# A change to a kernel

A Trainium2 kernel in raw Bass. Each change is traced through the code before it is run; then its result is given, and at the end why.

## The inputs

From the reference program:

~~~python
D_MODEL = 1024
BATCH = 1
SEQ = 512
DEPTH = 2
PLE_DIM = 256
HEAD_DIM = 64
DA_HEADS = 4
DA_V = 2 * HEAD_DIM
DA_QK = DA_HEADS * 2 * HEAD_DIM
DA_WIDTH = DA_HEADS * DA_V
MLA_HEADS = 8
MLA_NOPE = 64
MLA_ROPE = 32
MLA_V = 64
MLA_Q_RANK = 256
MLA_KV_RANK = 128
MLA_WIDTH = MLA_HEADS * MLA_V
SW_HEADS = 8
SW_KV_HEADS = 2
SW_GROUP = SW_HEADS // SW_KV_HEADS
SW_WINDOW = 128
SW_WIDTH = SW_HEADS * HEAD_DIM
N_BRANCHES = 3
REL_BUCKETS = 32
REL_MAX_DIST = 128
BIAS_HEADS = DA_HEADS + SW_HEADS
Q_BLOCK = 128
ROPE_THETA = 10000.0
EPS = 1e-6
NEG = -1e30
IN_SIZES = (DA_QK, DA_QK, DA_WIDTH, DA_WIDTH,
            MLA_Q_RANK, MLA_KV_RANK, MLA_ROPE, MLA_WIDTH,
            SW_HEADS * HEAD_DIM, SW_KV_HEADS * HEAD_DIM, SW_KV_HEADS * HEAD_DIM, SW_WIDTH,
            N_BRANCHES * D_MODEL)
IN_TOTAL = sum(IN_SIZES)
N_A_LAYERS = DEPTH // 2
N_B_LAYERS = DEPTH - N_A_LAYERS
RMS_EPS = 1e-6
RET_HEADS = D_MODEL // 256
RET_QK_DIM = D_MODEL // RET_HEADS
RET_CHUNK = 128
def setup_inputs(seed=0):
    out = dict(first_inputs(seed))
    for name, value in second_inputs(seed + 1).items():
        if name != "x":
            out[name + "_2"] = value
    return out
def setup_inputs(seed=0):
    import zlib
    import numpy as np
    out = dict(_drawn_inputs(seed))
    spreads = {}
    factors = {'mla_q_norm': 3.226,
     'sw_sinks': 3.552,
     'ret_gn_gain_2': 4.827,
     'kv_norm_2': 5.278,
     'norm_mix_post_2': 4.051,
     'norm_ffn_pre_2': 3.164,
     'norm_ffn_post_2': 4.727,
     'ffn_conv_b_2': 4.657}
    for name, (base, spread) in spreads.items():
        noise = np.random.default_rng([zlib.crc32(name.encode()), seed]).standard_normal(out[name].shape)
        drawn = base * np.exp(spread * noise) if base else spread * noise
        out[name] = __import__('jax').numpy.asarray(drawn.astype(out[name].dtype))
    for name, factor in factors.items():
        out[name] = (out[name] * factor).astype(out[name].dtype)
    return out
~~~

## The kernel

This version passes the check below. Parts that the changes do not touch are left out, as marked.

~~~python
import math
from contextlib import ExitStack, contextmanager
import numpy as np
import concourse.bass as bass
from concourse import mybir
F32 = mybir.dt.float32
F32R = mybir.dt.float32r
I32 = mybir.dt.int32
ALU = mybir.AluOpType
ACT = mybir.ActivationFunctionType
P = 128
SEQ = 512
QT = SEQ // P
D = 1024
KT = D // P
DEPTH = 2
HEAD = 64
# ... lines 18 to 27 left out
RING = 2
SLOT = 12
LBANKS = 4
VBANK = 2
S0, TURN, OUTB = 4, 6, 7
# ... lines 33 to 55 left out
SEMAPHORES = (
    "loaded", "x_loaded", "scratch", "spread", "biased", "raw0", "raw1",
    "hi_done", "lo_done", "chunk_done",
    "dve_step", "act_step",
    "evicted", "part_done",
    "squared", "m_squared", "summed", "var_ready", "std_ready",
# ... lines 62 to 67 stand in the diff
    "stage_pe", "stage_act", "stage_dve",
# ... lines 69 to 75 stand in the diff
    STAGES += [f"{_s}{_l}" for _s in ("mix", "ple")]
STAGES += ["ret", "ffn0", "dil", "ffn1", "end"]
N_STAGES = len(STAGES)
# ... lines 79 to 85 left out
    def up(self, name, n=1):
        self.k[name] = self.k.get(name, 0) + n
# ... lines 88 to 90 left out
    def one(self, name):
        return self.add(name, 1)
    def at(self, name, plus=0):
        value = self.base.get(name, 0) + self.k.get(name, 0) + plus
        assert not isinstance(value, int) or value > 0, (name, value)
        return value
# ... lines 97 to 103 left out
        before, c0 = dict(self.k), self.c
# ... lines 105 to 169 left out
def two_stacks_kernel(nc, d, out):
    scratch = nc.dram_tensor("bias_vectors", (2, BHEADS, RV), F32, kind="Internal").ap()
    copies = nc.dram_tensor("bias_copies", (BHEADS, P, RV), F32, kind="Internal").ap()
    with ExitStack() as ctx:
        sems = {n: ctx.enter_context(nc.semaphore(n)) for n in SEMAPHORES}
# ... lines 175 to 185 left out
        ID = sb("ident", [P, P])
# ... lines 187 to 189 left out
        VAR = sb("var", [P, SEQ])
        TA = sb("ta", [P, SEQ])
# ... lines 192 to 197 left out
        def at(name, shape, offset, dt=F32):
            size = int(np.prod(shape[1:])) * 4
            assert offset + size <= arena_bytes, (name, offset + size, arena_bytes)
            return nc.alloc_sbuf_tensor_at(name, shape, dt, offset=base + offset)
# ... lines 202 to 223 left out
        BT = AR
# ... lines 225 to 231 left out
        MASK = at("mask", [P, SEQ], o + 21 * T1)
# ... lines 233 to 241 left out
        LAM = at("lam_in", [P, DEPTH, 4, HEAD], 11 * T1)
# ... lines 243 to 246 left out
        RY = at("ret_y", [P, QT, SEQ], 32 * T1)
        RVT = at("ret_vt", [P, QT, RET_V], 36 * T1)
        RSQ = at("ret_sq", [P, QT, SEQ], 36 * T1)
        RP = at("ret_p", [P, QT, SEQ], 40 * T1)
# ... lines 251 to 261 left out
        DO = at("dil_out", [P, KT, SEQ], 0)
# ... lines 263 to 266 left out
        DVT = [at(f"dil_vt{n}", [P, 3, QT, P], (30 + 9 * n) * T1) for n in range(2)]
        DP = [at(f"dil_p{n}", [P, 10 * P], 42 * T1 + n * 5 * P * 8) for n in range(2)]
        DPT = [at(f"dil_pt{n}", [P, SEQ], 47 * T1 + n * T1) for n in range(2)] + [VAR]
        DC = at("dil_cos", [P, SEQ], 49 * T1)
        DS = at("dil_sin", [P, SEQ], 50 * T1)
        DM = [at("dil_mask0", [P, 2 * P], 51 * T1), at("dil_mask1", [P, SEQ], 52 * T1),
              at("dil_mask2", [P, SEQ], 53 * T1)]
# ... lines 274 to 279 stand in the diff
        def gain(name, k=0):
            c = GAINS[name] + k
            return G[:, c:c + 1]
        banks = [ctx.enter_context(nc.psum_tensor(f"bank{b}", [P, SEQ], F32)) for b in range(8)]
        block = ctx.enter_context(nc.Block())
        @block.sync
        def _(sp):
            t = Tally(sp)
            for dst, src in ((G[:], d["gains"]), (COLS[:], d["columns"]), (ID[:], d["ident"]),
                             (POSI[:], d["positions"].to_broadcast([P, SEQ])), (OHF[:], d["oh_full"]),
                             (OHW[:], d["oh_window"]), (TAB[0:BUCKETS, :], d["rel_bias"]),
                             (LAM[:].rearrange("p a b c -> p (a b c)"),
                              d["da_lambda"].to_broadcast([P, DEPTH * 4 * HEAD])),
                             (MASK[:], d["masks"][:, 0, :])):
                sp.dma_start(dst, src).then_inc(sems["loaded"], t.add("loaded", 16))
            def load(w, width, i):
                slot = t.c % RING
                t.up("raw_free")
                sp.wait_ge(sems["raw_free"], t.at("raw_free"))
                src = w[i] if isinstance(i, int) else w[bass.ds(i, 1), :, :].rearrange("o p n -> p (o n)")
# ... lines 300 to 392 left out
        DAUX, DSCORES = 2, (3, 4, 5)
        def dil_bank(par, x):
            return (par + x) % 2
        def dil_width(i):
            return (key_blocks("sw", i)[1] + 2 * (i + 1)) * P
        UNITS = [(i, m) for i in range(QT) for m in range(2)]
# ... lines 399 to 401 left out
        def _(pe):
            t = Tally(pe)
            class Programs:
# ... lines 405 to 432 left out
                    pe.wait_ge(sems["lo_done"], t.at("lo_done", CREDITS["lo_done"]))
# ... lines 434 to 438 left out
                    pe.wait_ge(sems["evicted"], t.at("evicted", LBANKS - of))
# ... lines 440 to 477 left out
                    pe.wait_ge(sems["evicted"], t.at("evicted", LBANKS))
# ... lines 479 to 481 left out
                def attention(self, kind, l):
                    def s_unit(i, m):
                        kb, n = key_blocks(kind, i)
# ... lines 485 to 487 left out
                        pe.wait_ge(sems["scored"], t.at("scored"))
                        q = slice(i * P, (i + 1) * P)
                        kk = slice(kb * P, (kb + n) * P)
                        o_ = banks[S0 + m][:, 0:n * P]
# ... lines 492 to 499 left out
                        pe.wait_ge(sems["probs"], t.at("probs"))
                        t.up("pt_copied")
                        pe.wait_ge(sems["pt_copied"], t.at("pt_copied"))
                        for b in range(n):
                            ins = pe.transpose(banks[TURN][:, b * P:(b + 1) * P], SS[u % 4][:, b * P:(b + 1) * P], ID[:])
                        ins.then_inc(sems["turned"], t.one("turned"))
                    def pv_unit(n_unit, i, m, more=False):
                        kb, n = key_blocks(kind, i)
                        ahead = 1 if kind != "da" and (more or n_unit < len(UNITS) - 1) else 0
                        pe.wait_ge(sems["pt_copied"], t.at("pt_copied", CREDITS["pt_copied"] - ahead))
# ... lines 510 to 516 left out
                        ins.then_inc(sems["pv_done"], t.one("pv_done"))
# ... lines 518 to 539 left out
                            pe.wait_ge(sems["evicted"], t.at("evicted", LBANKS))
                        else:
                            pe.wait_ge(sems["evicted"], t.at("evicted", LBANKS - 1))
# ... lines 543 to 546 left out
                            pe.wait_ge(sems["evicted"], t.at("evicted", LBANKS - ahead))
# ... lines 548 to 556 left out
                            pe.wait_ge(sems["sum_used"], t.at("sum_used", CREDITS["sum_used"]))
# ... lines 558 to 562 left out
                    def body(it):
# ... lines 564 to 572 left out
                                    pe.wait_ge(sems["evicted"], t.at("evicted", LBANKS - 1))
# ... lines 574 to 577 left out
                                        pe.wait_ge(sems["sum_used"], t.at("sum_used"))
# ... lines 579 to 586 left out
                                    pe.wait_ge(sems["o_used"], t.at("o_used"))
# ... lines 588 to 590 left out
                            pe.wait_ge(sems["evicted"], t.at("evicted", LBANKS))
                            self.sums(3, 1, lambda k: TA[:])
                        else:
                            cuts = (0, 6, 9, 12, 15, 16) if kind == "mla" else (0, 6, 8, 10, 12, 14, 16)
                            for u, (i, m) in enumerate(UNITS):
# ... lines 596 to 598 left out
                                    pe.wait_ge(sems["evicted"], t.at("evicted", LBANKS - (kind == "sw")))
# ... lines 600 to 604 left out
                                if u == 0:
                                    if kind == "mla":
                                        pe.wait_ge(sems["v_token"], t.at("v_token"))
                                    pe.wait_ge(sems["o_used"], t.at("o_used"))
# ... lines 609 to 679 left out
                def retention(self):
                    t.up("operand", KT)
                    def body(h):
# ... lines 683 to 686 left out
                        def turn(j, later):
                            pe.wait_ge(sems["evicted"], t.at("evicted", LBANKS - later))
# ... lines 689 to 697 left out
                        pe.wait_ge(sems["rotated"], t.at("rotated"))
# ... lines 699 to 730 left out
                def dilated(self):
                    def tiles_of(par, x, ks, fresh=0):
# ... lines 733 to 736 left out
                        for k in ks:
                            if fresh:
                                pe.wait_ge(sems["operand"], t.at("operand", k + 1 + fresh))
                            ins = self.products(dil_bank(par, x), k, 8, hi, lo, k, k == 0, k == KT - 1)
                        if ks[-1] == KT - 1:
                            self.finish(ins)
                    def post(x, begun):
                        if x % 3 < 2:
# ... lines 745 to 748 left out
                            else:
                                pe.wait_ge(sems["rotated"], t.at("rotated"))
                            pe.matmul(banks[DAUX][:], PERM[:], (TA, TB)[x % 3][:], start=True, stop=True).then_inc(sems["swapped"], t.one("swapped"))
                            t.up("rotated")
# ... lines 753 to 758 stand in the diff
                        i, m = UNITS[u]
                        r = slice(64 * m, 64 * m + 64)
                        t.up("scored")
                        pe.wait_ge(sems["scored"], t.at("scored", CREDITS["scored"] - 1))
                        for g in range(3):
                            kb, n = key_blocks("sw" if g == 0 else "da", i)
                            ins = pe.matmul(banks[DSCORES[g]][:, 0:n * P], DQ[par][r, g, i * P:(i + 1) * P],
                                            DK[par][r, g, kb * P:(kb + n) * P], start=True, stop=True)
                        ins.then_inc(sems["s_ready"], t.one("s_ready"))
                    def t_group(u, g):
                        i, m = UNITS[u]
                        at_ = sum(key_blocks("sw" if f == 0 else "da", i)[1] for f in range(g)) * P
                        t.up("pt_copied")
                        pe.wait_ge(sems["pt_copied"], t.at("pt_copied"))
                        for b in range(key_blocks("sw" if g == 0 else "da", i)[1]):
                            ins = pe.transpose(banks[TURN][:, b * P:(b + 1) * P], DP[u % 2][:, at_ + b * P:at_ + (b + 1) * P], ID[:])
                        ins.then_inc(sems["turned"], t.one("turned"))
                    def pv_unit(par, u):
                        i, m = UNITS[u]
                        pe.wait_ge(sems["pt_copied"], t.at("pt_copied", CREDITS["pt_copied"]))
# ... lines 779 to 790 stand in the diff
                        for u in range(len(UNITS)):
                            if u + 1 < len(UNITS):
                                s_unit(par, u + 1)
                            if u == 0:
                                if more:
                                    tiles_of(nxt, 0, range(KT))
                                post(8, more)
# ... lines 798 to 813 stand in the diff
                        tiles_of(0, x, range(KT), {0: -2 * KT, 1: -KT - 1}.get(x, 0))
                        if x == 0:
                            self.prenorm(SQD)
                        if x < 8:
                            post(x, False)
                    pe.wait_ge(sems["rotated"], t.at("rotated"))
# ... lines 820 to 828 left out
        def _(act):
            t = Tally(act)
            def hi_part():
                if t.c >= len(WIDTH):
                    return
                slot, n = t.c % RING, WIDTH[t.c] * P
# ... lines 835 to 847 left out
            class Programs:
# ... lines 849 to 855 left out
                def setup(self):
                    act.dma_start(X[:], d["x_t"]).then_inc(sems["x_loaded"], t.add("x_loaded", 16))
                    act.sem_inc(sems["pt_copied"], 1)
# ... lines 859 to 861 left out
                    act.activation(SIN[:], TA[:], ACT.Sin).then_inc(sems["std_ready"], t.one("std_ready"))
# ... lines 863 to 865 left out
                    act.activation(sm(DEN, 4), sm(MX, 4), ACT.Exp).then_inc(sems["std_ready"], t.one("std_ready"))
# ... lines 867 to 884 left out
                def v_out(self, dst, bank=TURN):
                    t.up("v_turned")
                    act.wait_ge(sems["v_turned"], t.at("v_turned"))
                    act.copy(dst, banks[bank][:].rearrange("p (b k) -> p b k", b=QT)).then_inc(sems["v_token"], t.one("v_token"))
# ... lines 889 to 901 left out
                def attention(self, kind, l):
                    def e_unit(u, m):
                        _, n = key_blocks(kind, UNITS[u][0])
                        t.up("scored")
                        act.wait_ge(sems["scored"], t.at("scored", CREDITS["scored"]))
                        if kind == "sw":
                            act.activation(sm(ES + u), sm(ST + m), ACT.Exp, bias=sm(NM + u)).then_inc(sems["act_step"], t.one("act_step"))
                        act.activation(SS[u % 4][:, 0:n * P], SS[u % 4][:, 0:n * P], ACT.Exp, bias=sm(NM + u), accum_out=sm(DEN + u)).then_inc(sems["exped"], t.one("exped"))
                    def c_unit(n_unit, i):
                        _, n = key_blocks(kind, i)
                        t.up("turned")
                        act.wait_ge(sems["turned"], t.at("turned", CREDITS["turned"]))
                        t.up("pv_done")
                        act.wait_ge(sems["pv_done"], t.at("pv_done"))
                        act.copy(PT[n_unit % 2][:, 0:n * P], banks[TURN][:, 0:n * P]).then_inc(sems["pt_copied"], t.one("pt_copied"))
# ... lines 917 to 928 left out
                    def body(it):
                        more = not isinstance(it, int) or it < 3
                        t.up("o_used")
                        if kind == "da":
# ... lines 933 to 941 left out
                            act.wait_ge(sems["pv_done"], t.at("pv_done", CREDITS["pv_done"]))
                            act.wait_ge(sems["o_used"], t.at("o_used", CREDITS["o_used"]))
                            act.activation(TA[:], banks[OUTB][:], ACT.Square).then_inc(sems["squared"], t.one("squared"))
# ... lines 945 to 947 left out
                        else:
# ... lines 949 to 957 left out
                            if more and kind == "mla":
                                act.wait_ge(sems["pv_done"], t.at("pv_done", CREDITS["pv_done"] - 1))
                                self.v_out(VT[:], VBANK)
                    t.turns(4, body)
                def gates(self, l):
                    def body(it):
                        for j in range(6):
# ... lines 965 to 967 left out
                            T_ = (TA, TB)[j % 2]
                            act.activation(T_[:], T_[:], ACT.Sigmoid).then_inc(sems["gate"], t.one("gate"))
# ... lines 970 to 979 stand in the diff
                            for c in range(parts):
                                hi_part()
                            t.up("m_ready")
                            act.wait_ge(sems["m_ready"], t.at("m_ready"))
                            act.activation((TA, TB)[j][:], banks[j][:], ACT.Square).then_inc(sems["m_squared"], t.one("m_squared"))
                    t.turns(4, body)
                def ple(self, l):
# ... lines 987 to 991 left out
                    def body(it):
                        for j in range(2):
                            hi_part()
                            t.up("chunk_done")
                            act.wait_ge(sems["chunk_done"], t.at("chunk_done", CREDITS["chunk_done"]))
                            act.activation((TA, TB)[j][:], banks[2 * j][:], ACT.Sigmoid).then_inc(sems["gate"], t.one("gate"))
# ... lines 998 to 1042 left out
                    t.turns(RET_HEADS, body)
                def dilated(self):
                    def e_unit(u):
                        t.up("scored")
                        act.wait_ge(sems["scored"], t.at("scored", CREDITS["scored"]))
                        w = dil_width(UNITS[u][0])
                        act.activation(DP[u % 2][:, 0:w], DP[u % 2][:, 0:w], ACT.Exp, bias=sm(NM + u), accum_out=sm(DEN + u)).then_inc(sems["exped"], t.one("exped"))
                    def c_unit(u):
                        i, m = UNITS[u]
                        for g in range(3):
                            _, n = key_blocks("sw" if g == 0 else "da", i)
                            t.up("turned")
                            act.wait_ge(sems["turned"], t.at("turned", CREDITS["turned"]))
                            if g == 0:
                                act.wait_ge(sems["pv_done"], t.at("pv_done", CREDITS["pv_done"]))
                            act.copy(DPT[g][:, 0:n * P], banks[TURN][:, 0:n * P]).then_inc(sems["pt_copied"], t.one("pt_copied"))
                        t.up("pv_done")
                    def pair(par, more):
                        nxt = 1 - par
                        for u in range(len(UNITS)):
# ... lines 1063 to 1066 left out
                            if u == 0:
                                self.v_out(DVT[par][:, 2], DAUX)
                                if more:
                                    hi_part()
                            elif more and u % 3 == 2:
                                self.v_out(DVT[nxt][:, u // 3], DAUX)
# ... lines 1073 to 1077 left out
                    for x in range(9):
# ... lines 1079 to 1081 left out
                        if x % 3 == 2 and x < 8:
                            self.v_out(DVT[0][:, x // 3], DAUX)
# ... lines 1084 to 1092 left out
        def _(dve):
            t = Tally(dve)
            def lo_part():
                if t.c >= len(WIDTH):
                    return
                slot, n = t.c % RING, WIDTH[t.c] * P
                t.up("hi_done")
                dve.wait_ge(sems["hi_done"], t.at("hi_done"))
                dve.tensor_tensor(WL[slot][:, 0:n], RAW[slot][:, 0:n], WH[slot][:, 0:n].bitcast(F32), ALU.subtract).then_inc(sems["lo_done"], t.one("lo_done"))
# ... lines 1102 to 1104 left out
            def signal(name):
                dve.sem_inc(sems[name], 1)
                t.up(name)
            def chunk():
                t.up("chunk_done")
                dve.wait_ge(sems["chunk_done"], t.at("chunk_done", CREDITS["chunk_done"]))
            def split(hi, lo, src):
                dve.tensor_copy(hi, src).then_inc(sems["dve_step"], t.one("dve_step"))
                dve.wait_ge(sems["dve_step"], t.at("dve_step"))
                dve.tensor_tensor(lo, src, hi.bitcast(F32), ALU.subtract).then_inc(sems["dve_step"], t.one("dve_step"))
                dve.wait_ge(sems["dve_step"], t.at("dve_step"))
            def rstd(bank, n, dst=RSTD):
# ... lines 1117 to 1121 left out
                dve.reciprocal(dst[:], VAR[:]).then_inc(sems["dve_step"], t.one("dve_step"))
                dve.wait_ge(sems["dve_step"], t.at("dve_step"))
            class Programs:
                mine, stage = "stage_dve", 0
                def begin_stage(self):
                    dve.wait_ge(sems["stage_pe"], t.at("stage_pe"))
                    dve.wait_ge(sems["stage_act"], t.at("stage_act"))
                    dve.wait_ge(sems["stage_dve"], t.at("stage_dve"))
# ... lines 1130 to 1136 stand in the diff
                    t.up("loaded", 144)
                    dve.wait_ge(sems["loaded"], t.at("loaded"))
                    dve.memset(TAB[BUCKETS:BUCKETS + 1, :], 1.0).then_inc(sems["operand"], t.one("operand"))
                    dve.wait_ge(sems["operand"], t.at("operand"))
                    dve.tensor_copy(ANG[:], POSI[:]).then_inc(sems["dve_step"], t.one("dve_step"))
                    dve.wait_ge(sems["dve_step"], t.at("dve_step"))
                    dve.tensor_scalar(ANG[:], ANG[:], COLS[:, 0:1], None, ALU.mult).then_inc(sems["dve_step"], t.one("dve_step"))
                    dve.wait_ge(sems["dve_step"], t.at("dve_step"))
                    dve.tensor_scalar(TC[:], ANG[:], 1.0 / (2 * math.pi), None, ALU.mult).then_inc(sems["dve_step"], t.one("dve_step"))
                    dve.wait_ge(sems["dve_step"], t.at("dve_step"))
                    dve.tensor_scalar(TC[:], TC[:], MAGIC, None, ALU.add).then_inc(sems["dve_step"], t.one("dve_step"))
                    dve.wait_ge(sems["dve_step"], t.at("dve_step"))
                    dve.tensor_scalar(TC[:], TC[:], -MAGIC, None, ALU.add).then_inc(sems["dve_step"], t.one("dve_step"))
                    dve.wait_ge(sems["dve_step"], t.at("dve_step"))
                    for part in (TWO_PI_A, TWO_PI_B, TWO_PI_C):
                        dve.scalar_tensor_tensor(ANG[:], TC[:], -part, ANG[:], ALU.mult, ALU.add).then_inc(sems["dve_step"], t.one("dve_step"))
                        dve.wait_ge(sems["dve_step"], t.at("dve_step"))
                    dve.tensor_scalar(TB[:], ANG[:], math.pi / 2, None, ALU.add).then_inc(sems["dve_step"], t.one("dve_step"))
                    dve.wait_ge(sems["dve_step"], t.at("dve_step"))
                    dve.tensor_scalar(TC[:], TB[:], math.pi, -2 * math.pi, ALU.is_gt, ALU.mult).then_inc(sems["dve_step"], t.one("dve_step"))
                    dve.wait_ge(sems["dve_step"], t.at("dve_step"))
                    dve.tensor_tensor(TB[:], TB[:], TC[:], ALU.add).then_inc(sems["dve_step"], t.one("dve_step"))
                    dve.wait_ge(sems["dve_step"], t.at("dve_step"))
                    dve.tensor_scalar(TB[:], TB[:], 3.1415925, -3.1415925, ALU.min, ALU.max).then_inc(sems["dve_step"], t.one("dve_step"))
                    dve.wait_ge(sems["dve_step"], t.at("dve_step"))
                    dve.tensor_scalar(TA[:], ANG[:], 3.1415925, -3.1415925, ALU.min, ALU.max).then_inc(sems["var_ready"], t.one("var_ready"))
                    t.up("std_ready", 2)
                    dve.wait_ge(sems["std_ready"], t.at("std_ready"))
                    dve.tensor_scalar(SIN[:], SIN[:], COLS[:, 1:2], None, ALU.mult).then_inc(sems["dve_step"], t.one("dve_step"))
                    dve.wait_ge(sems["dve_step"], t.at("dve_step"))
                    for l in range(DEPTH):
                        for a in range(2):
                            ins = dve.tensor_tensor_reduce(TC[:, 0:HEAD], LAM[:, l, 2 * a, :], LAM[:, l, 2 * a + 1, :], 1.0, 0.0,
# ... lines 1170 to 1173 left out
                                ins.then_inc(sems["dve_step"], t.one("dve_step"))
                                dve.wait_ge(sems["dve_step"], t.at("dve_step"))
                    t.up("std_ready")
                    dve.wait_ge(sems["std_ready"], t.at("std_ready"))
                    for l in range(DEPTH):
                        dve.tensor_tensor(sm(LAMC + l), sm(DEN + 2 * l + 1), sm(DEN + 2 * l), ALU.subtract).then_inc(sems["dve_step"], t.one("dve_step"))
                        dve.wait_ge(sems["dve_step"], t.at("dve_step"))
                        dve.tensor_scalar(sm(LAMC + l), sm(LAMC + l), -LAM_INIT[l], None, ALU.add).then_inc(sems["dve_step"], t.one("dve_step"))
                        dve.wait_ge(sems["dve_step"], t.at("dve_step"))
                        dve.tensor_scalar(sm(SUBG + l), gain(f"subln{l}"), 1.0 - LAM_INIT[l], None, ALU.mult).then_inc(sems["dve_step"], t.one("dve_step"))
                        dve.wait_ge(sems["dve_step"], t.at("dve_step"))
# ... lines 1185 to 1187 left out
                        dve.tensor_copy(dst[:, 0:RV // 2], banks[2 * n][0:BHEADS, 0:RV // 2]).then_inc(sems["dve_step"], t.one("dve_step"))
                        dve.wait_ge(sems["dve_step"], t.at("dve_step"))
# ... lines 1190 to 1208 left out
                            dve.tensor_tensor(m[:, k, :], m[:, k, :], RSTD[:], ALU.mult).then_inc(sems["dve_step"], t.one("dve_step"))
                        if 0 < k <= KT:
                            dve.wait_ge(sems["dve_step"], t.at("dve_step", -1 if k < KT else 0))
# ... lines 1212 to 1215 left out
                def latents(self, l):
# ... lines 1217 to 1223 left out
                            dve.scalar_tensor_tensor(TC[:], LQ[:, k + a, :], gain(name, a), RSTD2[:], ALU.mult, ALU.mult).then_inc(sems["dve_step"], t.one("dve_step"))
                            dve.wait_ge(sems["dve_step"], t.at("dve_step"))
                            split(hi[:, a, :], lo[:, a, :], TC[:])
                    for j, dst in enumerate((LQ[:, 0, :], LQ[:, 1, :], LQ[:, 2, :], TA[:], TB[:], CK[:], VF[:])):
# ... lines 1228 to 1231 left out
                        dve.tensor_tensor(dst, banks[j % LBANKS][:], RSTD[:], ALU.mult).then_inc(sems["evicted"], t.one("evicted"))
                        dve.wait_ge(sems["evicted"], t.at("evicted", CREDITS["evicted"]))
# ... lines 1234 to 1240 left out
                    dve.tensor_tensor(TA[:], TA[:], COS[:], ALU.mult).then_inc(sems["dve_step"], t.one("dve_step"))
# ... lines 1242 to 1244 left out
                    dve.tensor_tensor(KR[:], TA[:], TB[:], ALU.add).then_inc(sems["dve_step"], t.one("dve_step"))
# ... lines 1246 to 1251 left out
                def attention(self, kind, l):
                    scale = float((HEAD + ROPE) ** -0.5) if kind == "mla" else float(HEAD ** -0.5)
                    branch = ("da", "mla", "sw").index(kind)
                    def u1(u):
# ... lines 1256 to 1260 left out
                        if kind == "da":
                            if m == 0:
                                t.up("turned")
                            dve.wait_ge(sems["turned"], t.at("turned", CREDITS["turned"] - 2))
# ... lines 1265 to 1267 left out
                        if kind == "sw":
                            bias = BT[:, (m + 1) * 2 * P - w:(m + 1) * 2 * P]
                        else:
                            bias = (BT if kind == "da" else MASK)[:, SEQ - w:SEQ]
                        passed()
                        dve.tensor_tensor_reduce(SS[u % 4][:, 0:w], banks[S0 + m][:, 0:w], bias, 1.0, LOWEST, ALU.add, ALU.max, sm(MX + u)).then_inc(sems["dve_step"], t.one("dve_step"))
# ... lines 1274 to 1278 left out
                        ins.then_inc(sems["scored"], t.one("scored"))
                    def u2(u):
                        i, m = UNITS[u]
                        w = key_blocks(kind, i)[1] * P
                        t.up("exped")
                        dve.wait_ge(sems["exped"], t.at("exped"))
                        if kind == "sw":
                            dve.tensor_tensor(sm(DEN + u), sm(DEN + u), sm(ES + u), ALU.add).then_inc(sems["dve_step"], t.one("dve_step"))
                            dve.wait_ge(sems["dve_step"], t.at("dve_step"))
                        dve.reciprocal(sm(RC1 + u), sm(DEN + u)).then_inc(sems["dve_step"], t.one("dve_step"))
                        dve.wait_ge(sems["dve_step"], t.at("dve_step"))
                        S_ = SS[u % 4][:, 0:w]
                        if kind != "da":
                            dve.tensor_scalar(S_, S_, sm(RC1 + u), None, ALU.mult).then_inc(sems["probs"], t.one("probs"))
                        elif m == 1:
                            dve.tensor_scalar(S_, S_, sm(RC1 + u), sm(LAMC + l), ALU.mult, ALU.mult).then_inc(sems["dve_step"], t.one("dve_step"))
                            dve.wait_ge(sems["dve_step"], t.at("dve_step"))
                            F_ = SS[(u - 1) % 4][:, 0:w]
                            dve.scalar_tensor_tensor(F_, F_, sm(RC1 + u - 1), S_, ALU.mult, ALU.add).then_inc(sems["probs"], t.one("probs"))
# ... lines 1298 to 1480 left out
                def ple(self, l):
# ... lines 1482 to 1489 left out
                    def body(it):
                        for j in range(2):
# ... lines 1492 to 1497 left out
                            dve.wait_ge(sems["evicted"], t.at("evicted", CREDITS["evicted"]))
# ... lines 1499 to 1502 left out
                def ffn_up(self, l):
# ... lines 1504 to 1507 left out
                    def body(it):
                        for j in range(2):
# ... lines 1510 to 1517 left out
                            dve.wait_ge(sems["evicted"], t.at("evicted", CREDITS["evicted"]))
# ... lines 1519 to 1525 left out
                            dve.tensor_tensor(TA[:], banks[2 * j + 1][:], RSTD[:], ALU.mult).then_inc(sems["evicted"], t.one("evicted"))
                            dve.wait_ge(sems["evicted"], t.at("evicted", CREDITS["evicted"]))
                            t.up("gate")
                            dve.wait_ge(sems["gate"], t.at("gate"))
                            dve.tensor_tensor(TA[:], TA[:], GL[j][:], ALU.mult).then_inc(sems["dve_step"], t.one("dve_step"))
# ... lines 1531 to 1535 left out
                def retention(self):
# ... lines 1537 to 1539 left out
                    def body(h):
                        for dst, b in ((RQ, 0), (RK, 2)):
                            for a in range(2):
# ... lines 1543 to 1546 left out
                                dve.tensor_tensor((TA, TB)[a][:], banks[b + a][:], RSTD[:], ALU.mult).then_inc(sems["evicted"], t.one("evicted"))
                                dve.wait_ge(sems["evicted"], t.at("evicted", CREDITS["evicted"]))
                            dve.tensor_tensor(dst[:, 0, :], TA[:], RC[:], ALU.mult).then_inc(sems["dve_step"], t.one("dve_step"))
# ... lines 1550 to 1552 left out
                            dve.tensor_tensor(dst[:, 0, :], dst[:, 0, :], TC[:], ALU.subtract).then_inc(sems["rotated"], t.one("rotated"))
                            dve.wait_ge(sems["rotated"], t.at("rotated"))
                            dve.tensor_tensor(dst[:, 1, :], TB[:], RC[:], ALU.mult).then_inc(sems["dve_step"], t.one("dve_step"))
                            dve.wait_ge(sems["dve_step"], t.at("dve_step"))
                            dve.tensor_tensor(TC[:], TA[:], RS[:], ALU.mult).then_inc(sems["dve_step"], t.one("dve_step"))
                            dve.wait_ge(sems["dve_step"], t.at("dve_step"))
                            dve.tensor_tensor(dst[:, 1, :], dst[:, 1, :], TC[:], ALU.add).then_inc(sems["rotated"], t.one("rotated"))
                            dve.wait_ge(sems["rotated"], t.at("rotated"))
# ... lines 1561 to 1573 left out
                        def gate_tile(e):
                            chunk()
                            dve.tensor_tensor(RP[:, e, :], banks[e][:], RSTD[:], ALU.mult).then_inc(sems["evicted"], t.one("evicted"))
                            dve.wait_ge(sems["evicted"], t.at("evicted", CREDITS["evicted"]))
# ... lines 1578 to 1605 left out
                def dilated(self):
# ... lines 1607 to 1610 left out
                    def evict(par, x):
                        chunk()
                        g, bank = x // 3, banks[dil_bank(par, x)]
                        if x % 3 == 0:
                            dve.scalar_tensor_tensor(TA[:], bank[:], float(HEAD ** -0.5), RSTD[:], ALU.mult, ALU.mult).then_inc(sems["evicted"], t.one("evicted"))
                        else:
                            dve.tensor_tensor((TB if x % 3 == 1 else DF)[:], bank[:], RSTD[:], ALU.mult).then_inc(sems["evicted"], t.one("evicted"))
                        dve.wait_ge(sems["evicted"], t.at("evicted", CREDITS["evicted"]))
                        if x % 3 < 2:
                            signal("operand")
                            dst, T_ = ((DQ, TA), (DK, TB))[x % 3]
                            dve.tensor_tensor(dst[par][:, g, :], T_[:], DC[:], ALU.mult).then_inc(sems["dve_step"], t.one("dve_step"))
                    def rotate(par, x):
                        dst = ((DQ, DK)[x % 3])[par][:, x // 3, :]
                        t.up("swapped")
                        dve.wait_ge(sems["swapped"], t.at("swapped"))
                        dve.tensor_tensor(TC[:], banks[DAUX][:], DS[:], ALU.mult).then_inc(sems["dve_step"], t.one("dve_step"))
                        dve.wait_ge(sems["dve_step"], t.at("dve_step"))
                        dve.tensor_tensor(dst, dst, TC[:], ALU.add).then_inc(sems["rotated"], t.one("rotated"))
                    def u1(u):
# ... lines 1631 to 1633 left out
                        if u >= 2:
                            t.up("turned", 3)
                            dve.wait_ge(sems["turned"], t.at("turned", CREDITS["turned"]))
                        at_ = 0
                        for g in range(3):
# ... lines 1639 to 1641 left out
                            dve.tensor_tensor_reduce(DP[u % 2][:, at_:at_ + w], banks[DSCORES[g]][:, 0:w],
                                    DM[g][:, full - w:full], 1.0, LOWEST, ALU.add, ALU.max, sm((MX, RC1, ES)[g] + u)).then_inc(sems["dve_step"], t.one("dve_step"))
                            dve.wait_ge(sems["dve_step"], t.at("dve_step"))
                            at_ += w
                        dve.tensor_tensor(sm(MX + u), sm(MX + u), sm(RC1 + u), ALU.max).then_inc(sems["dve_step"], t.one("dve_step"))
                        dve.wait_ge(sems["dve_step"], t.at("dve_step"))
# ... lines 1648 to 1660 stand in the diff
                            if u + 1 < len(UNITS):
                                u1(u + 1)
                            if more:
                                lo_part()
                                if u == 0:
                                    evict(nxt, 0)
# ... lines 1667 to 1684 stand in the diff
                            rstd(OUTB, D)
                        evict(0, x)
# ... lines 1687 to 1693 stand in the diff
                    t.turns(KT // 2, body)
            e = Programs()
# ... lines 1696 to 1714 left out
def lay_out(a):
# ... lines 1716 to 1719 left out
    sw_cols = [np.concatenate([np.arange(HEAD) + HEAD * h for h in (n, 4 + n)]) for n in range(4)]
# ... lines 1721 to 1797 left out
~~~

## The check

Each version is built for the chip and then run in the instruction-level simulator with its race detector on. The run must end, and the outputs must be finite and agree with the reference within bounds. A version can fail by a data race, a semaphore race, a deadlock, NaN or inf, wrong values, a read of memory that it has not written, or a refusal by the build. The simulator fills memory that was never written with NaN and refuses most reads of bytes that still belong to an earlier tile. The race detector takes semaphore waits and drains, with what follows from them, as order. Queue order serves between TensorE's matmuls and transposes, except in the row-tile case below; on another engine it does not order a compute instruction's write after an earlier compute instruction's read, whatever the distance. It also counts as data races, when nothing orders them, two engines on one PSUM bank and 32-partition quadrant, reads included; two matmuls from different row tiles of one tiling mode into one bank and quadrant; and two Pool instructions in which different Q7 cores both read or both write the same 16 partitions, the cores being counted from each operand's start partition. A wait on an engine's compute instruction covers its earlier compute instructions. Most reads of SBUF or PSUM bytes last written under another tensor's name are refused, padding included.

## Change 1, to the kernel above

~~~diff
--- before.py
+++ after.py
@@ -62,6 +62,7 @@
     "operand",
     "operand_hi", "m_ready", "x_ready",
     "made",
+    "o_scaled", "o_turned", "o_placed",
     "s_ready", "scored", "exped", "probs", "turned", "pt_copied", "pv_done", "o_used", "sum_used",
     "v_turned", "v_token", "z_ready", "gate_in", "gate", "swapped", "rotated", "y_copied", "centred",
     "small",
@@ -69,7 +70,7 @@
     "stage_loads", "stored", "waits_passed",
 )
 CREDITS = {"chunk_done": RING, "lo_done": RING, "evicted": LBANKS, "scored": 2, "turned": 4,
-           "pt_copied": 1, "pv_done": 2, "o_used": 1, "sum_used": 1}
+           "pt_copied": 1, "pv_done": 2, "o_used": 1, "o_placed": 1, "sum_used": 1}
 ALIASES = {"slot_free": "chunk_done", "raw_free": "lo_done"}
 STAGES = ["setup"]
 for _l in range(DEPTH):
@@ -274,6 +275,7 @@
         SQD = at("dil_sq", [P, KT, SEQ], 33 * T1)
         PERM = at("perm_sb", [P, P], 51 * T1 + T1 // 2)
         DF = RSTD2
+        OT = TA
         MX, NM, DEN, ES, RC1, SINK, ST, NST, LAMC, SUBG = 0, 8, 16, 24, 32, 40, 48, 50, 56, 58
         def sm(c, n=1):
             return SM[:, c:c + n]
@@ -753,6 +755,8 @@
                         else:
                             pe.wait_ge(sems["evicted"], t.at("evicted", LBANKS - begun))
                             pe.wait_ge(sems["rotated"], t.at("rotated"))
+                            if x == 8:
+                                pe.wait_ge(sems["o_placed"], t.at("o_placed", 1))
                             self.turn_v(DF, DAUX)
                             t.up("v_token")
                     def s_unit(par, u):
@@ -779,12 +783,12 @@
                         if u == 0:
                             t.up("o_used")
                             pe.wait_ge(sems["o_used"], t.at("o_used"))
-                        r = slice(64 * m, 64 * m + 64)
+                        o_ = slice(i * P + 64 * m, i * P + 64 * m + 64)
                         for g in range(3):
                             kb, n = key_blocks("sw" if g == 0 else "da", i)
                             for b in range(n):
-                                ins = pe.matmul(banks[OUTB][r, i * P:(i + 1) * P], DVT[par][:, g, kb + b, 64 * m:64 * m + 64],
-                                                DPT[g][:, b * P:(b + 1) * P], start=(g + b == 0), stop=(g == 2 and b == n - 1))
+                                ins = pe.matmul(banks[OUTB][:, o_], DPT[g][:, b * P:(b + 1) * P],
+                                                DVT[par][:, g, kb + b, 64 * m:64 * m + 64], start=(g + b == 0), stop=(g == 2 and b == n - 1))
                         ins.then_inc(sems["pv_done"], t.one("pv_done"))
                     def pair(par, more):
                         nxt = 1 - par
@@ -798,16 +802,22 @@
                             if more:
                                 tiles_of(nxt, u + 1, range(0, 3))
                                 post(u, True)
-                            t.up("probs")
-                            pe.wait_ge(sems["probs"], t.at("probs"))
+                            t.up("exped")
+                            pe.wait_ge(sems["exped"], t.at("exped"))
                             for g, ks in enumerate((range(3, 5), range(5, 7), range(7, 8))):
                                 t_group(u, g)
                                 if more:
                                     tiles_of(nxt, u + 1, ks)
                             pv_unit(par, u)
+                        pe.wait_ge(sems["rotated"], t.at("rotated"))
                         if more:
-                            pe.wait_ge(sems["rotated"], t.at("rotated"))
                             s_unit(nxt, 0)
+                        t.up("o_scaled")
+                        pe.wait_ge(sems["o_scaled"], t.at("o_scaled"))
+                        for b in range(QT):
+                            ins = pe.transpose(banks[DAUX][:, b * P:(b + 1) * P], OT[:, b * P:(b + 1) * P], ID[:])
+                        ins.then_inc(sems["o_turned"], t.one("o_turned"))
+                        t.up("o_placed")
                     self.postnorm(M2)
                     t.up("operand", 2 * KT)
                     for x in range(9):
@@ -970,10 +980,10 @@
                     t.turns(4, body)
                 def linear(self, parts, hi, lo, m, g, src=None):
                     if src is not None:
-                        t.up("o_used", KT)
+                        t.up("o_placed", KT)
                         for k in range(KT):
                             if k == KT - 1:
-                                act.wait_ge(sems["o_used"], t.at("o_used", CREDITS["o_used"]))
+                                act.wait_ge(sems["o_placed"], t.at("o_placed", CREDITS["o_placed"]))
                             act.copy(hi[:, k, :], src[:, k, :]).then_inc(sems["operand_hi"], t.one("operand_hi"))
                     def body(it):
                         for j in range(2):
@@ -1130,7 +1140,7 @@
                 def end(self):
                     dve.drain().then_inc(sems["stage_dve"], t.one("stage_dve"))
                 def setup(self):
-                    for n, c in (("lo_done", RING), ("evicted", LBANKS), ("scored", 2), ("o_used", 1), ("sum_used", 1)):
+                    for n, c in (("lo_done", RING), ("evicted", LBANKS), ("scored", 2), ("o_used", 1), ("o_placed", 1), ("sum_used", 1)):
                         dve.sem_inc(sems[n], c)
                     dve.memset(ONES[:], 1.0).then_inc(sems["dve_step"], t.one("dve_step"))
                     dve.wait_ge(sems["dve_step"], t.at("dve_step"))
@@ -1648,13 +1658,6 @@
                         dve.tensor_tensor(sm(MX + u), sm(MX + u), sm(ES + u), ALU.max).then_inc(sems["dve_step"], t.one("dve_step"))
                         dve.wait_ge(sems["dve_step"], t.at("dve_step"))
                         dve.tensor_scalar(sm(NM + u), sm(MX + u), -1.0, None, ALU.mult).then_inc(sems["scored"], t.one("scored"))
-                    def u2(u):
-                        w = dil_width(UNITS[u][0])
-                        t.up("exped")
-                        dve.wait_ge(sems["exped"], t.at("exped"))
-                        dve.reciprocal(sm(RC1 + u), sm(DEN + u)).then_inc(sems["dve_step"], t.one("dve_step"))
-                        dve.wait_ge(sems["dve_step"], t.at("dve_step"))
-                        dve.tensor_scalar(DP[u % 2][:, 0:w], DP[u % 2][:, 0:w], sm(RC1 + u), None, ALU.mult).then_inc(sems["probs"], t.one("probs"))
                     def pair(par, more, it):
                         nxt = 1 - par
                         for u in range(len(UNITS)):
@@ -1667,18 +1670,29 @@
                                     lo_part()
                                 if u % 3 < 2:
                                     rotate(nxt, u)
-                            if u + 1 < len(UNITS):
-                                u2(u + 1)
                             if more:
                                 evict(nxt, u + 1)
                         t.up("turned", 6)
                         t.up("pv_done", len(UNITS))
                         dve.wait_ge(sems["pv_done"], t.at("pv_done", CREDITS["pv_done"]))
-                        z = bass.ds(2 * it + par, 1)
-                        dve.tensor_scalar(DO[:, z, :].rearrange("p o n -> p (o n)"), banks[OUTB][:], 1.0, None, ALU.mult).then_inc(sems["o_used"], t.one("o_used"))
+                        dve.reciprocal(sm(RC1, len(UNITS)), sm(DEN, len(UNITS))).then_inc(sems["dve_step"], t.one("dve_step"))
+                        dve.wait_ge(sems["dve_step"], t.at("dve_step"))
+                        for u in range(len(UNITS)):
+                            o_ = slice(u * HEAD, (u + 1) * HEAD)
+                            ins = dve.tensor_scalar(OT[:, o_], banks[OUTB][:, o_], sm(RC1 + u), None, ALU.mult)
+                            if u + 1 < len(UNITS):
+                                ins.then_inc(sems["dve_step"], t.one("dve_step"))
+                                dve.wait_ge(sems["dve_step"], t.at("dve_step"))
+                            else:
+                                ins.then_inc(sems["o_scaled"], t.one("o_scaled"))
+                        dve.wait_ge(sems["o_scaled"], t.at("o_scaled"))
+                        signal("o_used")
                         if more:
                             u1(0)
-                            u2(0)
+                        t.up("o_turned")
+                        dve.wait_ge(sems["o_turned"], t.at("o_turned"))
+                        z = bass.ds(2 * it + par, 1)
+                        dve.tensor_scalar(DO[:, z, :].rearrange("p o n -> p (o n)"), banks[DAUX][:], 1.0, None, ALU.mult).then_inc(sems["o_placed"], t.one("o_placed"))
                     for x in range(9):
                         lo_part()
                         if x == 0:
@@ -1687,7 +1701,6 @@
                         if x % 3 < 2:
                             rotate(0, x)
                     u1(0)
-                    u2(0)
                     def body(it):
                         pair(0, True, it)
                         pair(1, not isinstance(it, int) or it < KT // 2 - 1, it)
~~~

### Trace

**Step 1, the hunks.**
- Semaphore names `o_scaled`, `o_turned`, `o_placed` are added, and `o_placed` gets a credit of 1.
- `OT = TA` is a second Python name for one tensor.
- `post` at `x == 8` gains a wait on `o_placed` before `turn_v(DF, DAUX)`.
- `pv_unit` swaps operands: output `banks[OUTB][:, o_]`, 128 by 64.
- PE `pair` waits on `exped` instead of `probs`. The `rotated` wait becomes unconditional, and four transposes of `OT` into `DAUX` (bank 2) are added.
- ACT `linear` counts `o_placed` instead of `o_used`.
- DVE setup seeds `o_placed`.
- DVE `u2` is removed. The end of `pair` takes eight reciprocals, scales `OUTB` into `OT`, signals `o_used`, runs `u1(0)`, then copies bank 2 into `DO`.

**Step 2, the arithmetic.** Stationary `DPT[g]` block is [128 keys, 128 queries] and moving `DVT` slice is [128 keys, 64], so the product is [128 queries, 64] fp32: 256 bytes in one bank, legal. For u=0 the columns are 0:64, for u=3 (i=1, m=1) 192:256, for u=7 448:512. DVE reads `u * HEAD`, giving the same 0, 192 and 448. Row q of `OT` holds query q, so `RC1 + u` is the right per-partition scalar. Transposing block b yields 128 feature rows by 128 queries at columns b·128, the layout the old code left in `OUTB`. Exps are at most 1 after the max is subtracted, and dividing by `DEN` after the sum is equal algebra. The values agree.

**Step 3, accumulation bits.** Does `start` of unit 1 destroy unit 0? All eight groups now share every quadrant of bank 7. The Trainium skill's PSUM page says the first matmul clears the bits of the whole bank in the written quadrants but not the data. Unit 0's group ends with its `stop` matmul before unit 1 issues, since `pv_unit` runs one unit at a time. No group is reopened, so the partial sums stand.

**Step 4, waits removed with `u2`.** `u2` made DVE wait on `exped` before touching `DP`. What now orders `u1(2)` writing `DP[0]` after ACT's exp of unit 0? `t.up("turned", 3)` with its wait covers PE's transposes of unit 0, and PE issued those after its `exped` wait. Across pairs, `u1(0)` follows the `pv_done` wait, which covers unit 7 and therefore both halves. `NM` and `DEN` columns are rewritten only after that wait too. ACT's next `accum_out` to `DEN` follows `scored` from `u1(0)`, issued after the reciprocal was waited for. `RC1` doubles as the group 1 maximum in `u1`: each unit's maximum is consumed before its `scored`, and the next `u1(0)` comes after the `o_scaled` wait. These all hold if PE's `exped` threshold is right.

**Step 5, the `exped` count on PE.** Does PE's tally start level with the semaphore? ACT also raises `exped` in `attention` through `e_unit`, while printed PE attention waits on `probs` and never raises its own `exped` tally. With counts carried through the whole kernel, the first wait in `dilated` would ask for 1 and pass at once, and PE would race ACT on `DP[0]`. Whether counts are carried is in the Tally and driver lines left out. Printed lines do bear on it: ACT's `linear` body is whole and runs `parts` chunks per j without raising `chunk_done`, yet `ple`, a later stage, waits on `chunk_done` at one more per j. That passing wait looks like a count local to its stage, and `begin_stage` waiting on all three engines, with `waits_passed` in the list, fits rebasing there. Lines hidden in `hi_part` or at the head of `ple` could explain it otherwise. On the stage-local reading the first wait needs 1 and unit 0 supplies it. The eighth wait of pair 0 needs 8, and pair 1 starts at 9, matching one increment per `e_unit`. This remains the main doubt.

**Step 6, `TA` as `OT`.** During a `more` pair, `evict(nxt, 6)` at u=5 fills `TA`, and PE's `PERM` product reads it in `post(6)` at u=6. DVE's `rotate(nxt, 6)` waits on `swapped`, which covers that read. x=7 uses `TB` and x=8 uses `DF`. DVE's own read, `T_ * DC`, precedes the `dve_step` wait after the reciprocal. The next `TA` write, `evict(nxt, 0)` in the next pair, follows the `o_turned` wait. ACT's squares into `TA` follow `m_ready` from DVE, after the transposes. The aliasing is covered in both directions.

**Step 7, bank 2.** Before the transposes, with `more`, the last user is `rotate(nxt, 7)`. PE has raised `rotated` for `post(7)` and waits. In the final pair the last use is `post(8)`, read by ACT's `v_out` at u=0. ACT's later `pt_copied` copies are waited for by PE and cover it. After the transposes, score and tile products use banks 3–5 and 0–1. `post(8)` asks for `o_placed` at 0+1 in pair 0, met by the seed, and at 1+1 in pair 1, met by pair 0's copy. DVE's read of bank 2 follows `o_turned`.

**Step 8, bank 7 and `o_used`.** PE's first `pv_unit` of pair 1 needs 2: the seed plus `signal("o_used")`. A bare sequencer increment is not completion, but `dve.wait_ge(sems["o_scaled"], ...)` stands right before it and follows waits on the other seven reads. The early release is sound.

**Step 9, deadlock at a pair's end.** PE issues `s_unit(nxt, 0)` before blocking on `o_scaled`. DVE raises `o_scaled` after `pv_done`, then runs `u1(0)`, whose `s_ready` is already on its way, then waits on `o_turned`, which PE raises without needing `u1(0)`. `s_unit(par, 1)` of the next pair needs `scored` from `u1(0)`, issued before DVE's wait. No cycle forms.

**Step 10, `DO` and `linear`.** ACT copies k=0 to 6 before its `o_placed` wait. Slice 6 is written after the last pair's `u1(0)` but before its `u1(1)`, and ACT waits on `scored` for unit 1, which covers it. Slice 7 waits for 8+1 = 9: seed plus eight copies. Whether PE uses bank 2 in the projection is in left-out lines.

**Step 11, weighing.** Shapes, columns, bank 7, bank 2 and `TA` close on printed waits. The riskiest new access is PE's transpose of `DP` straight after ACT's exp, closed by `pe.wait_ge(sems["exped"], t.at("exped"))` provided tallies are stage-local, as ACT's `chunk_done` suggests. Should they not be, the first failure would be a data race on `DP`. The forecast is a pass, with that reservation.

Verdict before the run: it passes the check (chance of passing: 64 in 100).

### Result

The version failed with a data race.

~~~text
RaceCondition: Single-core race (core 0)
READ(dil_p0_120) without proper synchronization with prior op WRITE(dil_p0_120) which is Activation instruction #1392, but this READ is only synchronized with Activation instructions through #1391.
Prior Instruction I-16562 : ACT Activation wait:S[scored]>=251 out=[dt.float32@dil_p0_120_set:[[1280, 128], [1, 384]], dt.float32@small_columns_set+16:[[64, 128], [1, 1]]] in=[dt.float32@dil_p0_120_set:[[1280, 128], [1, 384]], dt.float32@small_columns_set+8:[[64, 128], [1, 1]], 1, 0] func=ActivationFunctionType.Exp  update:S[exped]++1
Current Instruction I-11999 :  PE Matmult wait:S[pt_copied]>=329 out=[dt.float32@bank6_set:[[512, 128], [1, 128]]] in=[dt.float32@ident_set:[[128, 128], [1, 128]], dt.float32@dil_p0_120_set:[[1280, 128], [1, 128]]] start_tensor_calc=True stop_tensor_calc=True is_transpose=True tile_size=(128, 128) tile_position=(0, 0)  update:S[turned]++1
~~~

## Trying a fix

Step 5 names the fault: PE's `exped` tally omits attention. ACT's 251 and PE's 329 exceed any stage-local count; 251 - 2 - 192 = 57, likely the last pair's unit 0, where PE asks 57, not 249. PE's tally needs attention's 192 before `dilated`'s waits; `o_placed` starts level.

~~~diff
--- before.py
+++ after.py
@@ -732,4 +732,5 @@
                     t.turns(RET_HEADS, body)
                 def dilated(self):
+                    t.up("exped", DEPTH * 3 * 4 * len(UNITS))
                     def tiles_of(par, x, ks, fresh=0):
                         hi, lo = (H2H, H2L) if x % 3 == 0 else (HH, HL)
~~~

Two layers, three kinds, four turns and eight units give 192, so each PE wait in `dilated` now names its own unit's exponential. The awaited increment never depends on the transposes behind the wait, so no cycle appears. The risk is a left-out user of `exped`: a larger total would leave the race and a smaller one would deadlock. The counts 251 and 329 both fit attention alone plus seven pairs. Chance of passing: 84 in 100.

The patched version passed the check.

The pass confirms that the counts are carried and that the missing `exped` total was the fault; the patched version was not run on a chip. The patch cures it and keeps the whole change. The driver lines are left out, so that attention runs twice with three kinds was inferred; the printed 251 and 329 fit it. A clean run excludes a deadlock from too high a count, but does not by itself prove 192 exact. No other printed place needs mending.

## Why change 1 failed

The rule, from the code, is that a threshold must count every earlier increment of its semaphore, because `at` adds the carried `base` and `k`. The old kernel was protected by `probs`, which PE also waits for in attention and which `u2` raised after waiting for the exp. A chip could be harmed too: the Trainium skill's architecture page says engines synchronise only through semaphores, so PE could transpose scores not yet exponentiated (not run).

The trace in hindsight. Step 5 went wrong. It stated the exact failure, "PE would race ACT on `DP[0]`", then set it aside as a doubt because a `chunk_done` wait "looks like a count local to its stage". That inference assumed `hi_part` and the start of `ple` count nothing.

Printed lines pointed the other way. Credits are seeded once, in `setup` (`for n, c in (("lo_done", RING), ...`), yet later stages add `CREDITS` to their thresholds. Nothing printed re-seeds a credit, as clearing counts at a stage would require.

Step 4 inherits the error: its claim that `turned` covers the exp rests on PE's `exped` wait, which did not cover it. With the total added in the patched version the argument holds. Step 8's "needs 2" is also a stage-local number: attention uses `o_used` too, so the carried threshold is higher, though the ordering it argues stands. Step 1's summary also miscounts: there is one reciprocal over eight columns, not eight. The line that step 11 says closes the riskiest access is the faulty wait itself.

To carry over. When an engine starts waiting on an existing semaphore, check that its tally includes every increment made in earlier stages, and look at where the credits are seeded before assuming counts restart.
